# A change to a kernel

A Trainium2 kernel in Tile. Each change is traced through the code before it is run; then its result is given, and at the end why.

## The inputs

From the reference program:

~~~python
D_MODEL = 1024
BATCH = 1
SEQ = 1024
DEPTH = 1
CHUNK = 64
N_MIXERS = 2
SB_HEADS = 16
SB_HEAD_DIM = D_MODEL // SB_HEADS
Q_BLOCK = 128
LRU_WIDTH = D_MODEL
LRU_BLOCKS = 16
LRU_BLOCK_W = LRU_WIDTH // LRU_BLOCKS
LRU_C = 8.0
CONV_W = 4
D_FF = 2816
NORM_EPS = 1e-6
kernel_name = "macaron_stickbreak_rglru_hybrid"
_drawn_inputs = setup_inputs
def setup_inputs(seed: int = 0) -> dict:
    key = jax.random.key(seed)
    keys = iter(jax.random.split(key, 40))
    def normal(shape, scale):
        return jax.random.normal(next(keys), shape, jnp.float32) * scale
    def gain(n):
        return 1.0 + normal((n,), 0.02)
    def lam_init(n):
        a_c = jax.random.uniform(next(keys), (n,), jnp.float32, 0.9, 0.999)
        a = a_c ** (1.0 / LRU_C)
        return jnp.log(a) - jnp.log1p(-a)
    d, f, w = D_MODEL, D_FF, LRU_WIDTH
    p = {}
    p["x"] = normal((BATCH, SEQ, d), 1.0)
    p["l0_ff1_norm"] = gain(d)
    p["l0_ff1_w_in"] = normal((d, 2 * f), d ** -0.5)
    p["l0_ff1_w_out"] = normal((f, d), f ** -0.5)
    p["l0_mix_norm"] = gain(d)
    p["l0_sb_w_qkv"] = normal((d, 3 * SB_HEADS * SB_HEAD_DIM), d ** -0.5)
    p["l0_sb_q_norm"] = gain(SB_HEAD_DIM)
    p["l0_sb_k_norm"] = gain(SB_HEAD_DIM)
    p["l0_sb_w_o"] = normal((SB_HEADS * SB_HEAD_DIM, d), d ** -0.5)
    p["l0_ff2_norm"] = gain(d)
    p["l0_ff2_w_in"] = normal((d, 2 * f), d ** -0.5)
    p["l0_ff2_w_out"] = normal((f, d), f ** -0.5)
    p["l1_ff1_norm"] = gain(d)
    p["l1_ff1_w_in"] = normal((d, 2 * f), d ** -0.5)
    p["l1_ff1_w_out"] = normal((f, d), f ** -0.5)
    p["l1_mix_norm"] = gain(d)
    p["l1_lru_w_in"] = normal((d, 2 * w), d ** -0.5)
    p["l1_lru_conv_w"] = normal((CONV_W, w), CONV_W ** -0.5)
    p["l1_lru_conv_b"] = normal((w,), 0.01)
    p["l1_lru_w_r"] = normal((LRU_BLOCKS, LRU_BLOCK_W, LRU_BLOCK_W), LRU_BLOCK_W ** -0.5)
    p["l1_lru_b_r"] = normal((w,), 0.01)
    p["l1_lru_w_i"] = normal((LRU_BLOCKS, LRU_BLOCK_W, LRU_BLOCK_W), LRU_BLOCK_W ** -0.5)
    p["l1_lru_b_i"] = normal((w,), 0.01)
    p["l1_lru_lambda"] = lam_init(w)
    p["l1_lru_w_o"] = normal((w, d), w ** -0.5)
    p["l1_ff2_norm"] = gain(d)
    p["l1_ff2_w_in"] = normal((d, 2 * f), d ** -0.5)
    p["l1_ff2_w_out"] = normal((f, d), f ** -0.5)
    return p
def setup_inputs(seed=0):
    import zlib
    import numpy as np
    out = dict(_drawn_inputs(seed))
    spreads = {}
    factors = {'l0_ff1_norm': 5.878,
     'l0_mix_norm': 4.449,
     'l0_sb_q_norm': 8.0,
     'l0_sb_k_norm': 8.0,
     'l0_ff2_norm': 8.0}
    for name, (base, spread) in spreads.items():
        noise = np.random.default_rng([zlib.crc32(name.encode()), seed]).standard_normal(out[name].shape)
        drawn = base * np.exp(spread * noise) if base else spread * noise
        out[name] = __import__('jax').numpy.asarray(drawn.astype(out[name].dtype))
    for name, factor in factors.items():
        out[name] = (out[name] * factor).astype(out[name].dtype)
    return out
~~~

## The kernel

This version passes the check below. Parts that the changes do not touch are left out, as marked.

~~~python
from contextlib import ExitStack, contextmanager, nullcontext
from functools import partial
import concourse.bass as bass
import concourse.tile as tile
from concourse import mybir
from concourse._compat import with_exitstack
from concourse.masks import make_identity
F32 = mybir.dt.float32
F32R = mybir.dt.float32r
I32 = mybir.dt.int32
AF = mybir.ActivationFunctionType
ALU = mybir.AluOpType
AX = mybir.AxisListType
PSUM = bass.MemoryType.PSUM
P = 128
T = 1024
D = 1024
F = 2816
H = 16
DH = 64
NT = T // P
KD = D // P
NJ = F // P
NP = H // 2
EPS = 1e-6
NHALF = 512
ORDER = (4, 5, 6, 7, 0, 1, 2, 3)
BANKS = {"bz": 3, "bq": 2, "bt": 2, "bo": 1, "ka": 2, "kc": 2, "kb": 4, "ma": 4, "mb": 4}
ON_POOL = {"wo0", "wo1", "wo2"}
PARTS = {"a": 10.0, "b": 14.0, "c": 21.0, "d": 16.0}
PAIR = sum(PARTS.values())
UNITS = {"a": (1, 1), "b": (0, 0), "c": (1, 0), "d": (0, 1)}
BEFORE = {"a": (0, 1), "b": (1, 1), "c": (0, 0), "d": (1, 0)}
FILLS = {"a": 4, "b": 6, "c": 8, "d": 6}
LOADS = (("c", 14.0), ("c", 15.0), ("d", 9.0), ("d", 10.0))
SHARES = (
# ... lines 37 to 40 left out
TURN, APPLY = 4.0, 2.3
RAW = 6
RH = 4
H_TILES = 8
U_TILES = 18
PLACES = (9, 10, 11, 12, 8, 13, 14, 15, 4, 5, 6, 7, 3, 0, 2, 1)
IN_TURN = ("ka", "kc", "kb", "ma", "mb")
CHUNK = 256
NQ = NJ // 2
CHUNKS = ((0, 1), (2, 3), (4, 5), (6, 7), (8, 9), (10,))
SEVEN = (
    (5, "ma", True, (((0, 0), -1), ((0, 1), 1))),
    (1, "mb", True, (((0, 0), 1), ((1, 1), 1))),
    (4, "ma", True, (((1, 0), 1),)),
    (3, "mb", True, (((0, 1), 1), ((1, 1), 1))),
    (7, "ma", False, (((0, 0), 1),)),
    (2, "mb", True, (((1, 0), 1), ((1, 1), -1))),
    (6, "ma", True, (((1, 1), 1),)),
)
EARLY_CHUNKS = 3
BY_BLOCK = 3
SOON = 40
ON_POOL_H = {2: (1,), 6: (1, 3, 5)}
LATE = ((2, (0, 1)), (4, (2, 3)))
W_OF = {
    1: ((0, 0), (1, 1), "add"), 2: ((0, 0),), 3: ((0, 1), (1, 1), "subtract"), 4: ((1, 0), (0, 0), "subtract"),
    5: ((1, 1),), 6: ((0, 0), (0, 1), "add"), 7: ((1, 0), (1, 1), "add"),
}
H_OF = {
    1: ((0, 0), (1, 1), "add"), 2: ((0, 1), (1, 1), "add"), 3: ((0, 0),), 4: ((1, 1),), 5: ((0, 0), (1, 0), "add"),
    6: ((0, 1), (0, 0), "subtract"), 7: ((1, 0), (1, 1), "subtract"),
}
PROJECTION = ("wa", "wb", "wc", "wd", "x0", "we", "wf", "wg", "wh", "wi", "wj", "wk", "wl", "x1")
WO_FIRST = ("raw2", "raw3", "raw4", "raw5", "wa", "wd", "wb", "wc")
WO_SECOND = ("we", "wf", "wg", "wh", "wi", "wj", "wk", "wl")
EARLY = ("bq",)
ROUND = ("bq", "bt", "bq", "bt", "bo")
@with_exitstack
def macaron_kernel(ctx, tc, x, g1, w1_in, w1_out, gm, w_qkv, gq, gk, w_o, g2, w2_in, w2_out, out):
    nc = tc.nc
    act, dve, pool_e, pe, sp = nc.scalar, nc.vector, nc.gpsimd, nc.tensor, nc.sync
    cpool = ctx.enter_context(tc.tile_pool(name="cpool", bufs=1))
    dram = ctx.enter_context(tc.tile_pool(name="dram", bufs=1, space=bass.MemoryType.DRAM))
    turn = [0]
    place = {"u": 0, "rp": 0, "raw": 0, "rh": 0, "h": 0}
    def lane(name):
        return pool_e if name in ON_POOL else dve
    @contextmanager
    def pools(*names, side=None):
        with ExitStack() as s:
            yield {n: s.enter_context(tc.tile_pool(name=n, bufs=2, side=side, reuse_waits="tile")) for n in names}
    psum = []
    @contextmanager
    def banks(name):
        with tc.tile_pool(name=name, bufs=1, space=PSUM, reuse_waits="tile") as p:
            psum.append((p, {}))
            yield
            psum.pop()
    @contextmanager
    def as_at(mark):
        now = tc.cur_priority
        tc.cur_priority = mark
        yield
        tc.cur_priority = now
    @contextmanager
    def sooner(n):
        n = min(n, tc.cur_priority)
        tc.cur_priority -= n
        yield
        tc.cur_priority += n
    def bank(tag):
        p, used = psum[-1]
        if tag not in IN_TURN:
            return p.tile([P, NHALF], F32, name=tag, bufs=BANKS[tag])
        i = used[tag] = (used.get(tag, -1) + 1) % BANKS[tag]
        return p.tile([P, NHALF], F32, name=f"{tag}{i}", bufs=1)
    def lay_banks():
        p, _ = psum[-1]
        for tag, i in (("ma", 0), ("ma", 1), ("mb", 0), ("mb", 1), ("ma", 2), ("ma", 3), ("mb", 2), ("mb", 3)):
            p.tile([P, NHALF], F32, name=f"{tag}{i}", bufs=1)
    def any_bank(tags=ROUND):
        turn[0] += 1
        return bank(tags[turn[0] % len(tags)])
    below = cpool.tile([P, 16], F32, name="below")
    ident = cpool.tile([P, P], F32, name="ident")
    make_identity(nc, ident)
    xh = cpool.tile([P, KD, T], F32R, name="xh")
    xl = cpool.tile([P, KD, T], F32R, name="xl")
    above = cpool.tile([P, 104], F32, name="above")
    pool_e.memset(below, 0.0)
    pool_e.memset(above, 0.0)
    x_keep = [dram.tile([T, D], F32, name=f"x_keep{i}") for i in range(2)]
    o_keep = [dram.tile([NP * P, T], F32, name=f"o_keep{n}") for n in "hl"]
    def split(raw, hi, lo, engine=None):
        return (
            act.activation(hi, raw, AF.Copy).ins,
            (engine or dve).tensor_tensor(lo, raw, hi.bitcast(F32), op=ALU.subtract).ins,
        )
    def rsqrt(pool, ss, inv_n, y=None):
        shape = list(ss.shape)
        a, u = (pool.tile(shape, F32, name=f"rs_{n}", bufs=2 if y is None else 1) for n in "au")
        if y is None:
            y = pool.tile(shape, F32, name="rs_y")
            dve.tensor_scalar(a, ss, inv_n, EPS, op0=ALU.mult, op1=ALU.add)
        else:
            act.activation(a, ss, AF.Copy, scale=inv_n, bias=EPS)
        dve.tensor_scalar(y.bitcast(I32), a.bitcast(I32), -0.5, -550020641.0, op0=ALU.mult, op1=ALU.add)
        for _ in range(3):
            dve.scalar_tensor_tensor(out=u, in0=y, scalar=0.5, in1=a, op0=ALU.mult, op1=ALU.mult)
            dve.tensor_tensor(u, u, y, op=ALU.mult)
            dve.scalar_tensor_tensor(out=y, in0=u, scalar=1.5, in1=y, op0=ALU.subtract, op1=ALU.mult)
        return y
    def load_gain(pl, g):
        t = pl["xs"].tile([P, D], F32, name="gain", bufs=1)
        sp.dma_start(t, g.broadcast_to([P, D]))
        return t
    HALVES = [slice(c * NHALF, (c + 1) * NHALF) for c in range(2)]
    def rows(tb):
        return slice(tb * P, (tb + 1) * P)
    def squares(pl, row, tbs, ss, halves=(0, 1)):
        for i, tb in enumerate(tbs):
            for h in halves:
                junk = pl["hs"].tile([P, NHALF], F32, name="hs", bufs=1)
                act.activation(junk, row(tb, h), AF.Square, accum_out=ss[:, i, h : h + 1])
    def rates(pl, row, tbs, ss=None):
        n = len(tbs)
        if ss is None:
            ss = pl["xs"].tile([P, n, 2], F32, name="ss")
            squares(pl, row, tbs, ss)
        st = pl["xs"].tile([P, n], F32, name="st")
        dve.tensor_tensor(st, ss[:, :, 0], ss[:, :, 1], op=ALU.add)
        return rsqrt(pl["xs"], st, 1.0 / D)
    def norm(pl, row, tbs, gain, ss=None, r=None, behind=None):
        if r is None:
            r = rates(pl, row, tbs, ss)
        turns = []
        for i, tb in enumerate(tbs):
            xs = pl["xs"].tile([P, D], F32, name="xs")
            with tc.issue_after(behind) if behind is not None else nullcontext():
                for h in range(2):
                    dve.scalar_tensor_tensor(
                        out=xs[:, HALVES[h]], in0=row(tb, h), scalar=r[:, i : i + 1], in1=gain[:, HALVES[h]],
                        op0=ALU.mult, op1=ALU.mult,
                    )
            turns.append(partial(turned, xs, tb))
        return turns
    def turned(xs, tb, bk, tl=None):
        for d in range(2):
            tp = bank(bk)
            for k in range(4):
                pe.transpose(tp[:, k * P : (k + 1) * P], xs[:, (4 * d + k) * P : (4 * d + k + 1) * P], ident)
            dst = (slice(None), slice(4 * d, 4 * d + 4), slice(tb * P, (tb + 1) * P))
            tp = tp.rearrange("p (k c) -> p k c", c=P)
# ... lines 194 to 203 left out
            else:
                dve.tensor_tensor(t3, tp, t3, op=ALU.subtract)
                dve.tensor_tensor(t2, tp, t1, op=ALU.subtract)
                pool_e.tensor_tensor(t4, t4, t2, op=ALU.subtract)
    def mm3(dst, pairs, start=True, stop=True, onto=False):
        n = len(pairs)
        for i, ((ah, al), (bh, bl)) in enumerate(pairs):
            pe.matmul(dst, ah, bh, start=start and i == 0, stop=False, skip_group_check=onto)
            pe.matmul(dst, ah, bl, start=False, stop=False, skip_group_check=onto)
            pe.matmul(dst, al, bh, start=False, stop=stop and i == n - 1, skip_group_check=onto)
    def mixed(pl):
        return [pl[f"tl{i}"].tile([P, 4, NHALF], F32, name=f"tl{i}", bufs=1) for i in range(4)]
    def in_turn(pl, name, n, shape, dt):
        i = place[name] % n
        place[name] += 1
        return pl[f"{name}{i}"].tile(shape, dt, name=name, bufs=1)
    def raw_tile(pl):
        return in_turn(pl, "raw", RAW, [P, D], F32)
    def stream(pl, w_in, q, part):
        c0 = part * F + q * 2 * P
        halves = []
        for d in range(2):
            raw = raw_tile(pl).rearrange("p (k c) -> p k c", k=4)
            sp.dma_start(
                raw, w_in[d * NHALF : (d + 1) * NHALF, c0 : c0 + 2 * P].rearrange("(k p) c -> p k c", p=P)
            )
            halves.append(raw)
        return halves
    def columns(raw, j):
        return raw[:, :, j * P : (j + 1) * P]
    def operand_raw(pl, w_out, keep, m, c):
        qs = CHUNKS[c]
        n = len(qs)
        w_q = w_out.rearrange("(q j p) c -> p q j c", j=2, p=P)
        parts = []
        for j, h in W_OF[m][:2]:
            parts.append(raw_tile(pl).rearrange("p (q c) -> p q c", q=2)[:, :n])
            sp.dma_start(parts[-1], w_q[:, qs[0] : qs[0] + n, j, HALVES[h]])
        h = in_turn(pl, "rh", RH, [P, D], F32) if "rh0" in pl else raw_tile(pl)
        parts.append(h.rearrange("p (q c) -> p q c", q=2)[:, :n])
        sp.dma_start(parts[-1], keep[m][c])
        return parts
    def u_tile(pl):
        return in_turn(pl, "u", U_TILES, [P, 4, P], F32R)
    def small(pl, name):
        if name == "h":
            return in_turn(pl, "h", H_TILES, [P, NHALF], F32)
        return pl[name].tile([P, NHALF], F32, name=name, bufs={"s": 5, "sf": 4, "g": 5}[name])
    def unit(pl, src, engine, behind=None):
        hi, lo = u_tile(pl), u_tile(pl)
        if behind is not None:
            pool_e.tensor_tensor(lo[:, 0, 0:1], behind, behind, op=ALU.mult)
        split(src, hi, lo, engine)
        return hi, lo
    T0, T1 = HALVES[1], HALVES[0]
    def first_weights(pl, raws, behind=None, at=0):
        place["u"], place["h"] = at, at // 2 % H_TILES
        return {
            (j, part): [unit(pl, columns(raws[part][d], j), pool_e, behind) for d in range(2)]
            for part in range(2)
            for j in range(2)
        }
    def first_pair(pl, us, turns):
        hb = {}
        n = 0
        for t, c in ((0, T0), (1, T1)):
# ... lines 270 to 283 left out
            for j in range(2):
                h = small(pl, "h")
                g = pl[f"h{(place['h'] + 3) % H_TILES}"].tile([P, NHALF], F32, name="h", bufs=1)
                act.activation(g, ps[j, 0], AF.Silu)
                dve.tensor_tensor(h, ps[j, 1], g, op=ALU.mult)
                hb[j, t] = h
        return hb
    def ffn_in(pl, w_in, keep, tl, hb, right, last):
        def put(q, hb, behind=None):
            c = next(i for i, qs in enumerate(CHUNKS) if q in qs)
            for m in (3, 4, 1, 2, 6, 5, 7):
                of = H_OF[m]
                src = hb[of[0]]
                if len(of) == 3:
                    src = small(pl, "h")
                    if behind is not None:
                        dve.tensor_scalar(src[:, 0:1], behind, 1.0, None, op0=ALU.mult)
                    dve.tensor_tensor(src, hb[of[0]], hb[of[1]], op=getattr(ALU, of[2]))
                sp.dma_start(keep[m][c][:, q - CHUNKS[c][0], :], src)
        parts = []
        for i in (0, 1, 3):
            hi, lo = (pl[f"t{i}{n}"].tile([P, 4, NHALF], F32R, name=f"t{i}{n}", bufs=1) for n in "hl")
# ... lines 306 to 310 left out
        def quarter(d, c):
            return [(xh[:, 4 * d + k, c], xl[:, 4 * d + k, c]) for k in range(4)]
        b11, b21, b22 = quarter(0, T0), quarter(1, T0), quarter(1, T1)
        t1, t2, t4 = parts
        t3 = quarter(0, T1)
        def prepare(raw, behind=None):
            a11, a12, a21, a22 = (columns(raw[d], j) for j in range(2) for d in range(2))
            f = {}
            us = {}
            def mix(n, x, y, op):
                f[n] = small(pl, "sf").rearrange("p (k c) -> p k c", c=P)
                if behind is not None:
                    dve.tensor_scalar(f[n][:, 0, 0:1], behind, 1.0, None, op0=ALU.mult)
                dve.tensor_tensor(f[n], x, y, op=op)
# ... lines 325 to 328 left out
            us["a12"] = unit(pl, a12, pool_e)
            us["s2"] = unit(pl, f["s2"], pool_e)
            mix("s4", a12, f["s2"], ALU.subtract)
            us["s4"] = unit(pl, f["s4"], pool_e)
            mix("s3", a11, a21, ALU.subtract)
            us["s3"] = unit(pl, f["s3"], pool_e)
            us["a22"] = unit(pl, a22, pool_e)
            return us
        def product(b, w, xs, fresh):
            mm3(b, [((w[0][:, k], w[1][:, k]), xs[k]) for k in range(4)], start=fresh, onto=not fresh)
        def seven(us, result):
            def copy(b):
                s = small(pl, "s")
                act.activation(s, b, AF.Copy)
                return s
            def out(j, t, b, s):
                dve.tensor_tensor(result(j, t), b, s, op=ALU.add)
            a, c = bank("ka"), bank("kc")
            product(a, us["a11"], b11, True)
            s1 = copy(a)
            product(c, us["s1"], t1, True)
            s5 = copy(c)
            b = bank("kb")
            product(b, us["a12"], b21, True)
            out(0, 0, b, s1)
            product(a, us["s2"], t2, False)
            s2 = copy(a)
            product(c, us["s4"], b22, False)
            out(0, 1, c, s2)
            product(a, us["s3"], t3, False)
            s3 = copy(a)
            out(1, 1, a, s5)
            b = bank("kb")
            product(b, us["a22"], t4, True)
            out(1, 0, b, s3)
        more = ExitStack()
        pl = pl | more.enter_context(pools("sf", "s", "g", side="right"))
        before = hb
        for q in range(1, NQ):
            gs, hb = {}, {}
            def gate(j, t):
                gs[j, t] = small(pl, "g")
                return gs[j, t]
            def up(j, t):
                hb[j, t] = small(pl, "h")
                return hb[j, t]
# ... lines 375 to 382 left out
            if q == NQ - 1:
                last()
            seven(us, up)
            for k, h in hb.items():
                pool_e.tensor_tensor(h, h, gs[k], op=ALU.mult)
            put(q, hb)
        more.close()
    def ffn_out(pl, w_out, keep, x_from, ahead, at):
        place["rp"] = 0
        x_sb = [pl[f"x{h}"].tile([P, NT, NHALF], F32, name=f"x{h}", bufs=1) for h in range(2)]
        def room(n):
            i = PLACES[place["rp"] % len(PLACES)]
            place["rp"] += 1
            return pl[f"rp{i}"].tile([P, 2, NHALF], F32R, name="rp", bufs=1)[:, :n]
        def operands(m, c):
            n = len(CHUNKS[c])
            *w, h = ahead.pop((m, c), None) or operand_raw(pl, w_out, keep, m, c)
            if len(w) == 2:
                dve.tensor_tensor(w[0], w[0], w[1], op=getattr(ALU, W_OF[m][2]))
            wh, wl, hh, hl = (room(n) for _ in range(4))
            marks = *split(w[0], wh, wl, pool_e), *split(h, hh, hl, pool_e if c in ON_POOL_H.get(m, ()) else dve)
            return (wh, wl), (hh, hl), marks
        def load(th, h):
            for tb in range(4 * (1 - th), 4 * (1 - th) + 4):
                sp.dma_start(x_sb[h][:, tb, :], x_from[rows(tb), HALVES[h]])
        def finish_late(m, result, ops, part):
            c, ts = LATE[part]
            for t in ts:
                with tc.issue_after(ops[c][2][3]):
                    result(t)
            with tc.issue_after(ops[-1][2][0]), tc.issue_after(ops[-1][2][2]):
                at(x_sb, m, f"end {part}", ops)
        open_banks = {}
        loaded = set()
        for m, tag, fresh, goes in SEVEN:
            last = m == SEVEN[-1][0]
            late = m == SEVEN[-2][0]
            if fresh:
                open_banks[tag] = [bank(tag) for _ in range(4)]
            bs = open_banks[tag]
            ops = [operands(m, c) for c in range(len(CHUNKS))]
            for (th, h), _ in goes:
                if (th, h) not in loaded:
                    load(th, h)
                    loaded.add((th, h))
            def add(ts, cs):
                for c in cs:
                    (wh, wl), (hh, hl), _ = ops[c]
                    for i, q in enumerate(CHUNKS[c]):
                        for t in ts:
                            s = slice(t * P, (t + 1) * P)
                            mm3(
                                bs[t], [((hh[:, i, s], hl[:, i, s]), (wh[:, i], wl[:, i]))],
                                fresh and q == 0, q == NQ - 1, not fresh,
                            )
            def result(t, bs=bs, goes=goes):
                for (th, h), sign in goes:
                    xc = x_sb[h][:, 4 * (1 - th) + t, :]
                    dve.scalar_tensor_tensor(out=xc, in0=bs[t], scalar=0.5 * sign, in1=xc, op0=ALU.mult, op1=ALU.add)
            if last:
                late_result(ops, 0)
            n = len(CHUNKS) - BY_BLOCK if last else len(CHUNKS)
            for c in range(n):
                add(range(4), [c])
                at(x_sb, m, c, ops)
                if last and c == 0:
                    late_result(ops, 1)
            for t in range(4):
                add([t], range(n, len(CHUNKS)))
                if not late:
                    result(t)
                if last:
                    at(x_sb, m, f"block {t}", ops)
            if late:
                late_result = partial(finish_late, m, result)
            else:
                at(x_sb, m, "end", ops)
    def keeps(name):
        return {
            m: [dram.tile([P, len(qs), NHALF], F32, name=f"{name}_{m}_{c}") for c, qs in enumerate(CHUNKS)]
            for m in range(1, 8)
        }
    STREAM = (
# ... lines 466 to 468 left out
    SECOND = (*(f"rh{i}" for i in range(RH)), *(f"rp{i}" for i in range(len(PLACES))), "x0", "x1")
    RAWS = [f"raw{i}" for i in range(RAW)]
    MIXED = [f"tl{i}" for i in (0, 1, 3, 2)]
    SPLIT = [f"t{i}{n}" for i in (0, 1, 3) for n in "hl"]
    def early(pl, w_out, keep, ahead):
        for c in range(EARLY_CHUNKS):
            m = SEVEN[0][0]
            ahead[m, c] = operand_raw(pl, w_out, keep, m, c)
    keep = keeps("k1")
    pending = []
    with pools(*RAWS) as pr:
        ops = {}
        right = ExitStack()
        tl = mixed(right.enter_context(pools(*MIXED, side="right")))
        with banks("ps1"), pools(*STREAM) as pa:
            with pools("x") as px, pools("xs", "hs", side="right") as pl:
                rows_of = {}
                def load_x(tbs):
                    for tb in tbs:
                        rows_of[tb] = px["x"].tile([P, D], F32, name="x", bufs=NT)
                        sp.dma_start(rows_of[tb], x[rows(tb), :])
                def normed(tbs):
                    pending.extend(norm(pl, lambda tb, h: rows_of[tb][:, HALVES[h]], tbs, gain))
                def turn_rows(tbs):
                    while pending:
                        pending.pop(0)("kb", tl)
                    if tbs:
                        normed(tbs)
                load_x(ORDER[:2])
                gain = load_gain(pl, g1)
                ahead = [stream(pr, w1_in, 0, 0)]
                load_x(ORDER[2:4])
                ahead.append(stream(pr, w1_in, 0, 1))
                load_x(ORDER[4:])
                for tb in ORDER[:2]:
                    normed((tb,))
                us = first_weights(pa | pr, ahead, pending[1].args[0][:, D - 1 :])
                turn_rows(ORDER[2:4])
                at = {(0, 3): 4, (1, 1): 6, (2, 1): 8}
                hb = first_pair(
                    pa | pr, us, {w: lambda i=i: turn_rows(ORDER[i : i + 2]) for w, i in at.items()}
                )
            with pools(*SPLIT) as pt:
                ffn_in(pa | pr | pt, w1_in, keep, tl, hb, right, lambda: early(pr, w1_out, keep, ops))
        late, stores = [], []
        norms = ExitStack()
        pn = norms.enter_context(pools("xs", "hs", side="right"))
        with banks("ps2"), pools(*SECOND) as pl:
            lay_banks()
            gain_m = load_gain(pn, gm)
            half = pn["xs"].tile([P, 4, 2], F32, name="half", bufs=1)
            def at(x_sb, m, where, ops):
                def row(tb, h):
                    return x_sb[h][:, tb, :]
                def store(tbs, hs):
                    for tb in tbs:
                        for h in hs:
                            sp.dma_start(x_keep[0][rows(tb), HALVES[h]], row(tb, h))
                def turn_rows(bk, n):
                    for _ in range(n):
                        pending.pop(0)(bk)
                if (m, where) == (7, "end"):
                    pending.extend(norm(pn, row, (4, 5), gain_m))
                    store((4, 5, 6, 7), (0, 1))
                elif (m, where) == (2, 2):
                    turn_rows("ma", 2)
                elif (m, where) == (2, 3):
                    late.append(rates(pn, row, (6, 7)))
                elif (m, where) == (6, 0):
                    pending.extend(norm(pn, row, (6, 7), gain_m, r=late.pop(), behind=ops[4][2][3]))
                elif m == 2 and str(where).startswith("end"):
                    ts = slice(*((0, 2), (2, 4))[int(where[-1])])
                    squares(pn, row, range(4)[ts], half[:, ts], (0,))
                elif m == 6 and str(where).startswith("block"):
                    t = int(where[-1])
                    turn_rows("mb", (2, 0, 0, 1)[t])
                    squares(pn, row, (t,), half[:, t : t + 1], (1,))
                    last_norm = lambda: pending.extend(norm(pn, row, (t,), gain_m, half[:, t : t + 1]))
                    if t < 3:
                        last_norm()
                    else:
                        late.append(last_norm)
                    stores.append(partial(store, (t,), (0, 1)))
            ffn_out(pl | pr, w1_out, keep, x, ops, at)
    on_banks = ExitStack()
    on_banks.enter_context(banks("psa"))
    seen = cpool.tile([P, 2], F32, name="seen")
    marks = []
    with ExitStack() as stack:
        pl = dict(stack.enter_context(pools(
            "raw_qkv", "wq1", "wq0", "wq2", "wq3", "vst0", "qk1", "qk0", "vst1", "sq", "st1", "st0",
        )))
        g_sb = []
        for nm, src in (("gq", gq), ("gk", gk)):
            t = cpool.tile([P, 1], F32, name=nm + "_sb")
            sp.dma_start(t, src)
            g_sb.append(t)
        def weights_of(p, state, behind, after=None):
            wh, wl = state["wq"] = {}, {}
            def step(n, k):
                if k % 4 == 0:
                    wq = pl[f"wq{(2 * p + k // 4) % 4}"]
                    state["h"], state["l"] = (wq.tile([P, 4, 3 * P], F32R, name=f"wq{n}", bufs=1) for n in "hl")
                h_, l_ = state["h"], state["l"]
                raw = pl["raw_qkv"].tile([P, 2, 3, P], F32, name="raw_qkv")
                src = w_qkv[k * P : (k + 2) * P, :].rearrange("(k p) (a c) -> p k a c", p=P, a=3)
                for i in range(2):
                    state["loaded"] = sp.dma_start(raw[:, i], src[:, i, :, p * P : (p + 1) * P]).ins
                ks = slice(k % 4, k % 4 + 2)
                raw = raw.rearrange("p k a c -> p k (a c)")
                for engine, to, f in behind[n]:
                    there = f().to_broadcast([P, 2])
                    engine.tensor_tensor((h_, l_)[to][:, ks, 0], there, there, op=ALU.mult)
                with tc.issue_after(after[k]) if after and k in after else nullcontext():
                    act.activation(h_[:, ks], raw, AF.Copy)
                for i in range(2):
                    k_ = k % 4 + i
                    pool_e.tensor_tensor(l_[:, k_, :], raw[:, i, :], h_[:, k_, :].bitcast(F32), op=ALU.subtract)
                    wh[k + i], wl[k + i] = h_[:, k % 4 + i, :], l_[:, k % 4 + i, :]
            return [partial(step, i // 2, k) for i, k in enumerate((4, 6, 0, 2) if p == 0 else (0, 2, 4, 6))]
        def qkv(p, state):
            def start(half):
                if half:
                    state["v"] = pl[f"vst{p % 2}"].tile([P, NT, 4, DH], F32R, name="vst", bufs=1)
                state["qk", half] = pl[f"qk{half}"].tile([P, 4, 6, DH], F32, name=f"qk{half}", bufs=1)
                state["ssq"] = pl["sq"].tile([P, 4, 4], F32, name="ssq", bufs=1)
            def step(half, i, ks):
                if i == 0 and ks.start == 0:
                    start(half)
                if ks.start == 0:
                    state["ps"] = bank("bq")
                room, ps = state["ps"][:, 3 * P :], state["ps"][:, : 3 * P]
                wh, wl = state["wq"]
                t = rows(half * 4 + i)
                mm3(ps, [((xh[:, k, t], xl[:, k, t]), (wh[k], wl[k])) for k in ks], ks.start == 0, ks.stop == KD)
                if ks.stop == KD:
                    finish(half, i, ps, room)
            def finish(half, i, ps, room):
                qk, ssq, vst = state["qk", half], state["ssq"], state["v"]
                sq = pl["sq"].tile([P, 4, DH], F32, name="sq")
                act.activation(sq.rearrange("p a b -> p (a b)"), ps[:, : 2 * P], AF.Square)
                act.activation(qk[:, i, 0:4].rearrange("p a b -> p (a b)"), ps[:, : 2 * P], AF.Copy)
                pv = ps[:, 2 * P :].rearrange("p (a b) -> p a b", b=DH)
                vh = vst[:, half * 4 + i, 0:4:3, :]
                state["evacuated"] = act.activation(vh, pv, AF.Copy).ins
                dve.tensor_tensor(vst[:, half * 4 + i, 1:3, :], pv, vh.bitcast(F32), op=ALU.subtract)
                dve.tensor_reduce(out=ssq[:, i, :], in_=sq, axis=AX.X, op=ALU.add)
                if i < 3:
                    return
                y = rsqrt(pl["sq"], ssq.rearrange("p a b -> p (a b)"), 1.0 / DH, room[:, :16])
                y = y.rearrange("p (a b) -> p a b", b=4)
                r = state["r"] = pl["sq"].tile([P, 4, 4], F32, name="r", bufs=1)
                dve.tensor_scalar(r[:, :, 0:2], y[:, :, 2:4], 1.0, None, op0=ALU.mult)
                rk = r[:, :, 0:1].unsqueeze(3).to_broadcast([P, 4, 2, DH])
                kv = qk[:, :, 2:3, :].to_broadcast([P, 4, 2, DH])
                pool_e.tensor_tensor(qk[:, :, 4:6, :], kv, rk, op=ALU.mult)
                for to in (2, 3):
                    rk = r[:, :, 1:2].to_broadcast([P, 4, DH])
                    pool_e.tensor_tensor(qk[:, :, to, :], qk[:, :, 3, :], rk, op=ALU.mult)
                f = state["f", half] = pl["sq"].tile([P, 2, 4, 2], F32, name=f"f{half}")
                for n, c in enumerate((0.125, -0.125)):
                    dve.tensor_scalar(f[:, n], y[:, :, 0:2], c, None, op0=ALU.mult)
            return [
                partial(step, half, i, ks)
                for half in (1, 0)
                for i in range(4)
                for ks in (range(0, 3), range(3, 6), range(6, KD))
            ]
        def turned_qk(qk, a0):
            tp = bank("bz")
            for i in range(4):
                src = qk[:, i, a0 : a0 + 2, :].rearrange("p a b -> p (a b)")
                pe.transpose(tp[:, i * P : (i + 1) * P], src, ident)
            return tp
        def parts(tp, g, hi, lo):
            act.activation(hi, tp, AF.Copy, scale=g)
            dve.scalar_tensor_tensor(out=lo, in0=tp, scalar=g, in1=hi.bitcast(F32), op0=ALU.mult, op1=ALU.subtract)
        def prep_q(state, half):
            tp = turned_qk(state["qk", half], 0)
            for i in range(2):
                own, other = slice(i * DH, (i + 1) * DH), slice((1 - i) * DH, (2 - i) * DH)
                q_s = state["q", i, half] = pl[f"st{half}"].tile([P, NHALF], F32R, name=f"q_s{half}")
                parts(tp[own], g_sb[0][own], q_s[own], q_s[other])
        def prep_k(state, hd, half):
            kh_s, kl_s = state["k", hd, half] = [
                pl[f"st{half}"].tile([P, NHALF], F32R, name=f"k{n}_s{half}") for n in "hl"
            ]
            parts(turned_qk(state["qk", half], 4 - 2 * hd), g_sb[1], kh_s, kl_s)
        def scores(state, hd, half):
            w = state["w", hd, half] = {}
            def step(tb, kb):
                L = T - tb * P
                if kb == half:
                    t = pl["w"].tile([P, T - tb % 4 * P], F32, name=f"w{hd}{tb % 4}", bufs=1)
                    om = t[:, L : 2 * L] if half else pl["om"].tile([P, T], F32, name="om")
# ... lines 664 to 675 left out
                for to, sign in ((wt[:, c0 : c0 + n], 0), (z, 1)):
                    act.activation(to, z, AF.Sigmoid, scale=state["f", half][:, sign, tb % 4, hd : hd + 1])
                least = first[:, P : P + 1].to_broadcast([P, n]) if c0 else first[:, :n]
                dve.tensor_tensor_scan(
                    om[:, c0 : c0 + n], z, least, initial=om[:, c0 - 1 : c0] if c0 else 0.0,
                    op0=ALU.mult, op1=ALU.max,
                )
                if c0 == 0:
                    pool_e.memset(wt[:, 0:1], 0.0)
                c1 = max(c0, 1)
                pool_e.tensor_tensor(wt[:, c1 : c0 + n], wt[:, c1 : c0 + n], om[:, c1 - 1 : c0 + n - 1], op=ALU.mult)
            return [partial(step, tb, kb) for tb in range(half * 4, half * 4 + 4) for kb in range(half, 2)]
        def values(state, p, hd, half):
            own, other = slice(hd * DH, (hd + 1) * DH), slice((1 - hd) * DH, (2 - hd) * DH)
            tb0 = half * 4
            now = {}
            def blocks(sb):
                return min(4, sb - tb0 + 1)
            def turn(sbs):
                w = state["w", hd, half]
                tp = bank("bt")
                n = 0
                for sb in sbs:
                    for i in range(max(blocks(sb), 2)):
                        c = (sb - tb0 - i) * P
                        src = w[tb0 + i][:, c : c + P] if i < blocks(sb) else first[:, P : 2 * P]
                        pe.transpose(tp[:, n : n + P], src, ident)
                        n += P
                th, tl = now[sbs] = [pl["th"].tile([P, NHALF], F32R, name=n) for n in ("th", "tl")]
                split(tp[:, :n], th[:, :n], tl[:, :n])
            def apply(sbs):
                if hd == 0 and sbs[0] == NT - 1:
                    state["o", half] = pl["o"].tile([P, NHALF], F32, name=f"o{half}", bufs=1)
# ... lines 709 to 713 left out
                for sb in sbs:
                    n = max(blocks(sb), 2) * P
                    vv = state["v"][:, sb, 2 * hd : 2 * hd + 2, :].rearrange("p a b -> p (a b)")
                    for i, t in enumerate(ts):
                        start, stop = sb == NT - 1 and i == 0, sb == tb0 and i == 1
                        pe.matmul(ot[:, :n], vv, t[:, c : c + n], start=start, stop=stop)
                    c += n
# ... lines 721 to 723 left out
                act.activation(o[own, :], ot[other, :], AF.Copy)
                dve.tensor_tensor(o[own, :], ot[own, :], o[own, :], op=ALU.add)
                if hd == 1 and p < NP - 1:
                    oh, ol = (
                        pl["w"].tile([P, T - i * P], F32R, name=f"w1{i}", bufs=1)[:, :NHALF] for i in (2, 3)
# ... lines 729 to 731 left out
                        sp.dma_start(to[rows(p), HALVES[half]], src.bitcast(F32))
                elif hd == 1:
                    split(o, xh[:, p, HALVES[half]], xl[:, p, HALVES[half]])
            groups = [(sb,) for sb in range(NT - 1, tb0 + 1, -1)] + [(tb0 + 1, tb0)]
            return [(partial(turn, sbs), partial(apply, sbs)) for sbs in groups]
        def load_o(half):
            for i in range(NP - 1):
                for to, src in zip((xh, xl), o_keep):
                    sp.dma_start(to[:, i, HALVES[half]].bitcast(F32), src[rows(i), HALVES[half]])
        states = [{} for _ in range(NP)]
        plan = []
        def spread(steps, t0, t1, at=0.5):
            plan.extend((t0 + (t1 - t0) * (i + at) / len(steps), f) for i, f in enumerate(steps))
        steps = qkv(0, states[0])
        last_x = ((pool_e, 0, lambda: xl[:, KD - 1, T - P : T - P + 1].bitcast(F32)),)
        for f in weights_of(0, states[0], ((), last_x)):
            f()
        with tc.issue_after(states[0]["loaded"]):
            for f in stores:
                f()
        first_q = ((pool_e, 0, lambda: states[0]["qk", 1][:, 0, 0, 0:1]),)
        evacuated = {}
        loads = weights_of(1, states[1], (first_q, first_q), evacuated)
        for i, f in enumerate(steps[:12]):
            f()
            if i == 8:
                evacuated[6] = states[0]["evacuated"]
            if i == 2:
                pending.pop(0)("bt")
                late.pop()()
            elif i in (5, 7, 9, 11):
                loads.pop(0)()
        while pending:
            pending.pop(0)("bt")
        norms.close()
        pl.update(stack.enter_context(pools("om", "w", "first", "th", "o")))
        first = pl["first"].tile([P, NHALF], F32, name="first", bufs=1)
        pool_e.memset(first, 0.0)
        dve.tensor_copy(first[:, :P], ident)
        spread(steps[12:], -30.0, -11.0)
        for p in range(-1, NP):
            this = states[p] if p >= 0 else None
            nxt = states[p + 1] if p < NP - 1 else None
            start, t = {}, PAIR * p
            for part, span in PARTS.items():
                start[part], t = t, t + span
            def put(part, t, f):
                plan.append((start[part] + t, f))
            for part, span in PARTS.items():
                state = nxt if part == "d" else this
# ... lines 782 to 789 left out
            if nxt is not None:
                if p >= 0:
                    fills = qkv(p + 1, nxt)
                    for part, span in PARTS.items():
                        for i in range(FILLS[part]):
                            put(part, (span - (3.0 if part == "d" else 0.0)) * (i + 0.5) / FILLS[part], fills.pop(0))
                put("c", 15.0, partial(prep_q, nxt, 1))
                put("c", 17.5 if p >= 0 else 20.0, partial(prep_k, nxt, 0, 1))
                put("d", 8.0, partial(prep_k, nxt, 1, 1))
            if this is not None:
                put("a", 5.0, partial(prep_q, this, 0))
                put("a", 7.5, partial(prep_k, this, 0, 0))
                put("b", 8.0, partial(prep_k, this, 1, 0))
            if 0 <= p < NP - 2:
                held = (
                    ((dve, 0, lambda s=nxt: s["r"][:, 0, 0:1]), (pool_e, 1, lambda s=nxt: s["qk", 1][:, 0, 4, 0:1])),
                    ((pool_e, 0, lambda s=nxt: s["qk", 0][:, 2, 0, 0:1]),),
                )
                for at, f in zip(LOADS, weights_of(p + 2, states[p + 2], held)):
                    put(*at, f)
            if p == NP - 2:
                def note(i, f):
                    pool_e.tensor_tensor(seen[:, i : i + 1], f(), f(), op=ALU.mult)
                put("c", 14.0, partial(note, 0, lambda s=nxt: s["qk", 1][:, 0, 4, 0:1]))
                put("d", 1.0, partial(note, 1, lambda s=nxt: s["k", 0, 1][1][:, 0:1].bitcast(F32)))
                put("c", 10.0, partial(load_o, 1))
                put("d", 15.5, lambda: marks.append(tc.cur_priority))
            if p == NP - 1:
                put("a", 2.5, partial(load_o, 0))
                for at, _, _ in SHARES:
                    put(*at, lambda: marks.append(tc.cur_priority))
        for _, f in sorted(plan, key=lambda e: e[0]):
            f()
    right = ExitStack()
    tl = mixed(right.enter_context(pools(*MIXED, side="right")))
    keep = keeps("k2")
    after = ExitStack()
    pr = after.enter_context(pools(*RAWS))
    pn = norms.enter_context(pools("xs", "hs", side="right"))
    with pools(*PROJECTION) as pl:
        pl = pl | pr | pn
        x_sb = [pl[f"x{h}"].tile([P, NT, NHALF], F32, name=f"x{h}", bufs=1) for h in range(2)]
        def out_weights(c, k, rooms):
            raw = pl[f"raw{k // 2 % 2}"].tile([P, D], F32, name="raw", bufs=1)
            sp.dma_start(
                raw.rearrange("p (k c) -> p k c", k=2),
                w_o[k * P : (k + 2) * P, c].rearrange("(k p) c -> p k c", p=P),
            )
            h_, l_ = (pl[n].tile([P, D], F32R, name=n.rstrip("2345"), bufs=1) for n in rooms[k : k + 2])
            if c is HALVES[0] and k < 6:
                there = seen[:, k // 2 : k // 2 + 1] if k < 4 else wo[-1][1][:, 0:1].bitcast(F32)
                pool_e.tensor_tensor((l_ if k < 4 else h_)[:, 0:1], there, there, op=ALU.mult)
            split(raw, h_, l_, lane(f"wo{k // 2}") if c is HALVES[0] else dve)
            return [(h_[:, s], l_[:, s]) for s in HALVES]
        def project(tb, ks, h, tags):
            o = any_bank(tags)
            t = rows(tb)
            mm3(o, [((xh[:, k, t], xl[:, k, t]), wo[k]) for k in ks])
            dve.tensor_tensor(x_sb[h][:, tb, :], o, x_sb[h][:, tb, :], op=ALU.add)
        wo = []
        place["raw"] = 2
# ... lines 851 to 861 left out
        gain = load_gain(pl, g2)
# ... lines 863 to 877 left out
    def turn_rest():
        while pending:
            pending.pop(0)("kb", tl)
        norms.close()
    ops = {}
# ... lines 883 to 886 left out
    with banks("ps4"), pools(*SECOND) as pl:
        lay_banks()
        def at(x_sb, m, where, ops):
            tbs, hs = (), ()
            if (m, where) == (7, "end"):
                tbs, hs = (4, 5, 6, 7), (0, 1)
            elif (m, where) == (2, "end 0"):
                tbs, hs = (0, 1), (0,)
            elif (m, where) == (2, "end 1"):
                tbs, hs = (2, 3), (0,)
            elif m == 6 and str(where).startswith("block"):
                tbs, hs = (int(where[-1]),), (1,)
            for tb in tbs:
                for h in hs:
                    sp.dma_start(out[rows(tb), HALVES[h]], x_sb[h][:, tb, :])
        ffn_out(pl | pr, w2_out, keep, x_keep[1], ops, at)
    after.close()
def kernel(**inputs):
    import numpy as np
    import concourse.bacc as bacc
    from concourse.bass_utils import run_bass_kernel_spmd
    def row(g):
        return np.asarray(g).reshape(1, D)
    def twice(g):
        return np.ascontiguousarray(np.concatenate([g, g]).reshape(P, 1))
# ... lines 912 to 927 left out
    aps = {
        k: nc.dram_tensor(k, v.shape, mybir.dt.from_np(v.dtype), kind="ExternalInput").ap()
        for k, v in arrays.items()
    }
    aps["out"] = nc.dram_tensor("out", (T, D), F32, kind="ExternalOutput").ap()
# ... lines 933 to 937 left out
~~~

## The check

Each version is built for the chip and then run in the instruction-level simulator with its race detector on. The run must end, and the outputs must be finite and agree with the reference within bounds. A version can fail by a data race, a semaphore race, a deadlock, NaN or inf, wrong values, a read of memory that it has not written, or a refusal by the build. The simulator fills memory that was never written with NaN and refuses most reads of bytes that still belong to an earlier tile. Tile gives a tile its slot at its first write; tiles of one tag take their slots in the order in which the code first writes them, while other ready work may be reordered; a deadlock over slots is found when the kernel is built.

## Change 1, to the kernel above

~~~diff
--- before.py
+++ after.py
@@ -169,7 +169,10 @@
             squares(pl, row, tbs, ss)
         st = pl["xs"].tile([P, n], F32, name="st")
         dve.tensor_tensor(st, ss[:, :, 0], ss[:, :, 1], op=ALU.add)
-        return rsqrt(pl["xs"], st, 1.0 / D)
+        y = pl["xs"].tile([P, n], F32, name="rs_y")
+        pool_e.tensor_scalar(st, st, 1.0 / D, EPS, op0=ALU.mult, op1=ALU.add)
+        pool_e.tensor_tensor(y, st, y, op=ALU.pow)
+        return y
     def norm(pl, row, tbs, gain, ss=None, r=None, behind=None):
         if r is None:
             r = rates(pl, row, tbs, ss)
~~~

### Trace

1. The diff has one hunk, in `rates`. It removes `return rsqrt(pl["xs"], st, 1.0 / D)`. It adds a tile `y` in pool "xs" (SBUF, tag `rs_y`, shape [P, n], F32, pool default `bufs=2`), a GpSimd `tensor_scalar` in place on `st`, a GpSimd `tensor_tensor(y, st, y, op=ALU.pow)`, and `return y`. No PSUM bank or explicit semaphore is touched.

2. What goes with the removed call. With `y is None`, `rsqrt` made `rs_a`, `rs_u` and `rs_y`. It wrote `a` with `dve.tensor_scalar(a, ss, inv_n, EPS, ...)`. It first wrote `y` with `dve.tensor_scalar(y.bitcast(I32), a.bitcast(I32), -0.5, -550020641.0, ...)`, before the three Newton rounds read it. That seed line was the first writer of `rs_y`, and `rates` no longer reaches it. The block held no manual waits or `issue_after` marks. `rsqrt` is still called in `finish` with `room[:, :16]`, which makes its own `rs_a` and `rs_u` in pool "sq".

3. Callers and shapes. `normed((tb,))` for `ORDER[:2]` gives tb = 4, then tb = 5, with n = 1. `turn_rows(ORDER[2:4])` gives (6, 7) with n = 2, and the `at` table gives (0, 1) and (2, 3). In `ffn_out`'s `at`: (4, 5) with n = 2, `rates(pn, row, (6, 7))` with n = 2, then `half[:, t : t + 1]` with n = 1 for t = 0..3. Do the shapes agree? `st` and `y` are both [128, n] in every call, and `norm` reads `r[:, i : i + 1]` for i < n. The shapes fit. The third norm's call lies in lines left out.

4. The first added instruction: `pool_e.tensor_scalar(st, st, 1.0 / D, EPS, op0=ALU.mult, op1=ALU.add)`. Is `st` written first? `dve.tensor_tensor(st, ss[:, :, 0], ss[:, :, 1], op=ALU.add)` covers all n columns on 128 partitions, and `squares` fills both halves of `ss`. The result is sum/1024 + 1e-6, the same value as the old `a`. The Trainium skill, "GPSIMD Engine Reference", says GpSimd has no access to PSUM; both operands are in SBUF pool "xs", so the placement is legal. The VectorE write and the GpSimd read are on one tile, and Tile orders that edge.

5. Neighbours on GpSimd. The second added instruction reads `st` straight after the first writes it. The same page warns that consecutive Pool instructions are no barrier between cores. Here each partition reads only its own row, so core k reads what core k wrote in partitions 16k..16k+15, and the dependency on `st` is tracked as well. The `unit(..., pool_e, behind)` instructions of `first_weights` read `pending[1].args[0][:, D - 1 :]`, the `xs` tile of tb = 5. They are written after both `rates` calls, so no cycle forms on the queue.

6. The second added instruction: `pool_e.tensor_tensor(y, st, y, op=ALU.pow)`. The arguments are out = `y`, first input = `st`, second input = `y`, so `y` is the exponent. Who writes `y` before this read? Between `y = pl["xs"].tile([P, n], F32, name="rs_y")` and this line stands only the `tensor_scalar`, whose output is `st`. No memset, copy or DMA names `y`, and the value -0.5 that an inverse square root needs appears nowhere in the hunk.

7. Trips by hand. First trip, tb = 4: `y` is [128, 1], 4 bytes a partition, in a slot of tag `rs_y` that nothing under this name has written; the instruction reads it as its own input. Second trip, tb = 5: the other of the two slots, equally unwritten. Third trip, (6, 7): [128, 2] reuses a slot where column 0 belongs to an earlier `rs_y` tile and column 1 was never written. Last printed trip, t = 3 in `late.pop()()`: again a fresh tile over an earlier tile's bytes. Every trip reads `y` before any write to that tile, on every schedule. Unrefused, st raised to NaN gives NaN in `r`, then in `xs`, `xh`, `xl` and the output.

8. Is `pow` legal in a GpSimd `tensor_tensor`? The Trainium skill does not say. Nor does it say how the builder treats a tile whose first write is also its first read. Both stay open as possible refusals.

9. Slots and space. `rs_y` keeps two slots and the same lifetime up to `norm`'s reads, including the held `late.pop()` result. `rs_a` and `rs_u` leave pool "xs", so space shrinks.

10. Weighing. The read of unwritten `y` is certain, and it comes in the first `rates` call, for tb = 4. NaN follows from that read and ranks after it. A build refusal over `pow` or the unwritten tile is possible and would come earlier, but no printed line establishes it. The forecast is a failure by a read of memory never written, at `pool_e.tensor_tensor(y, st, y, op=ALU.pow)`.

Verdict before the run: it reads memory that it has not written, or goes out of bounds (chance of passing: 1 in 100).

### Result

The version read memory that it had not written, or went out of bounds.

~~~text
RuntimeError: Attempt to read data for sbuf tensor rs_y_274 (id: 32) accessed memory that's uninitialized
~~~

## Trying a fix

Step 6 found this: `rs_y_274` is a tile that `rates` makes under `name="rs_y"`, uninitialized when the `pow` reads it as exponent. A repair that keeps `y` as the exponent must fill all n columns with -0.5 before that read; a GpSimd `memset` in `rates` serves every caller.

~~~diff
--- before.py
+++ after.py
@@ -171,4 +171,5 @@
         dve.tensor_tensor(st, ss[:, :, 0], ss[:, :, 1], op=ALU.add)
         y = pl["xs"].tile([P, n], F32, name="rs_y")
+        pool_e.memset(y, -0.5)
         pool_e.tensor_scalar(st, st, 1.0 / D, EPS, op0=ALU.mult, op1=ALU.add)
         pool_e.tensor_tensor(y, st, y, op=ALU.pow)
~~~

The `memset` writes [P, n] of `y`, so the `pow` reads -0.5 everywhere and gives the inverse square root of `st`. The run reached this read, so the build accepted `pow` on GpSimd. The in-place read and write stay within each partition. The remaining risks are the accuracy of `pow` and the `memset` waiting in the GpSimd queue for an `rs_y` slot; the printed readers of that slot do not appear to close a cycle. A pass is likely. Chance of passing: 86 in 100.

The patched version passed the check.

The run confirms that the `memset` cures the fault: with the exponent set to -0.5, `pow` on GpSimd gives outputs within bounds, and no deadlock or race appears. The patched version was not run on a chip. The patch gives up no part of the change; it adds one GpSimd instruction to each `rates` call. `rates` is the one printed place to mend, since `rsqrt` still writes its `y` before reading it.

## Why change 1 failed

The rule comes from the message: for most instructions, this `pow` among them, the bytes of a tile must be written before they are read, and naming a tile as an input supplies no value. Before the change, the seed line in `rsqrt`, `dve.tensor_scalar(y.bitcast(I32), a.bitcast(I32), ...)`, protected these lines. The code settles that a chip would be harmed too (not run): the exponent would be whatever the slot held, so `r` and the normalised rows would be wrong.

The trace in hindsight. Step 6 decided the case by reading the arguments as output and inputs and finding no writer of `y`; step 2 had named the seed line that the change bypassed. The runs settle both refusals left open in step 8: the build accepted `pow` in a GpSimd `tensor_tensor` and a tile whose first write is also its first read. The patched version keeps that `pow` in every `rates` call and passes. The slots in step 7 were assumed, and the message confirms neither slot nor trip. Step 3 marked the third norm's call as left out.

To carry over. When a helper call is replaced by inline instructions on a newly made tile, read each instruction's arguments as output and inputs, and find an earlier line that writes the bytes of every input, under that name or through a view of the tile. Check also that each constant the formula needs, here the exponent -0.5, is supplied somewhere.
